# A change to a kernel

A Trainium2 kernel in raw Bass. Each change is traced through the code before it is run; then its result is given, and at the end why.

## The inputs

From the reference program:

~~~python
D_MODEL = 1024
BATCH = 1
SEQ = 256
DEPTH = 1
PLE_DIM = 256
EPS = 1e-6
RET_HEADS = 4
RET_DK = 128
RET_DV = 128
RET_CHUNK = 128
SWA_HEADS = 8
SWA_KV_HEADS = 2
SWA_GROUP = SWA_HEADS // SWA_KV_HEADS
SWA_HD = 64
WINDOW = 128
N_GROUPS = 4
EXPERTS_PER_GROUP = 8
N_EXPERTS = N_GROUPS * EXPERTS_PER_GROUP
EXPERT_FF = 256
TOP_K = 2
RET_QK = RET_HEADS * RET_DK
RET_V = RET_HEADS * RET_DV
SWA_Q = SWA_HEADS * SWA_HD
SWA_KV = SWA_KV_HEADS * SWA_HD
IN_SPLITS = (RET_QK, RET_QK, RET_V, RET_V, SWA_Q, SWA_KV, SWA_KV, D_MODEL, D_MODEL)
IN_WIDTH = sum(IN_SPLITS)
DEPTH_2 = 2
CTX_LEN = 256
GRID_W = 64
N_BRANCHES = 3
NA_HEADS = 8
NA_HEAD_DIM = 64
NA_WIDTH = NA_HEADS * NA_HEAD_DIM
NA_WIN_H = 8
NA_WIN_W = 16
GM_GROUPS = 4
GM_CHUNK = 128
GM_GROUP_DIM = 128
GM_WIDTH = GM_GROUPS * GM_GROUP_DIM
MLA_HEADS = 8
MLA_Q_RANK = 256
MLA_KV_RANK = 128
MLA_NOPE = 64
MLA_ROPE = 32
MLA_V = 64
MLA_QK = MLA_NOPE + MLA_ROPE
ROPE_AXIS_PAIRS = MLA_ROPE // 4
ROPE_THETA = 10000.0
def setup_inputs(seed=0):
    out = dict(first_inputs(seed))
    for name, value in second_inputs(seed + 1).items():
        if name != "x":
            out[name + "_2"] = value
    return out
def setup_inputs(seed=0):
    import zlib
    import numpy as np
    out = dict(_drawn_inputs(seed))
    spreads = {}
    factors = {'ret_gn_g': 3.67,
     'q_norm_g': 4.237,
     'k_norm_g': 4.325,
     'b_router_group': 3.081,
     'b_router_expert': 2.678,
     'ple_gate_norm_g': 8.0,
     'ple_norm_g': 6.32,
     'ctx_2': 3.168,
     'g_norm1_2': 8.0,
     'g_norm2_2': 5.313,
     'na_q_gain_2': 8.0,
     'na_k_gain_2': 8.0,
     'na_rpb_2': 43.308,
     'gm_ln_g_2': 8.0,
     'gm_ln_b_2': 8.0,
     'gm_b_s_2': 8.0,
     'mla_cq_gain_2': 8.0,
     'mla_ckv_gain_2': 8.0,
     'mla_w_uq_2': 2.936,
     'mla_q_gain_2': 8.0,
     'mla_k_gain_2': 8.0,
     'attn_sinks': 8.0}
    for name, (base, spread) in spreads.items():
        noise = np.random.default_rng([zlib.crc32(name.encode()), seed]).standard_normal(out[name].shape)
        drawn = base * np.exp(spread * noise) if base else spread * noise
        out[name] = jnp.asarray(drawn.astype(out[name].dtype))
    for name, factor in factors.items():
        out[name] = (out[name] * factor).astype(out[name].dtype)
    return out
~~~

## The kernel

This version passes the check below. Parts that the changes do not touch are left out, as marked.

~~~python
from contextlib import ExitStack
import numpy as np
import concourse.bass as bass
from concourse import mybir
F32 = mybir.dt.float32
F32R = mybir.dt.float32r
ALU = mybir.AluOpType
ACT = mybir.ActivationFunctionType
AX = mybir.AxisListType
P = 128
D = 1024
KD = D // P
S = 256
ST = S // P
# ... lines 15 to 18 left out
N_GROUPS, PER_GROUP, FF = 4, 8, 256
N_EXP = N_GROUPS * PER_GROUP
FT = FF // P
# ... lines 22 to 24 left out
MLA_H, MLA_QK, MLA_NOPE, MLA_ROPE, MLA_V = 8, 96, 64, 32, 64
# ... lines 26 to 40 left out
LC_G, LC_B, LC_WS, LC_BS, N_LC = 0, 512, 1024, 1536, 2048
RING = 3
SLOT = 2048
CHUNK = 1024
BUFS = 3
# ... lines 46 to 52 left out
MOD_TILES = 6 * KD
MOD_LATE = 14
MOD_EARLY = 2 * KD
# ... lines 56 to 69 stand in the diff
        self.block_at = {}
        self.block_end = {}
        self.tiles = []
# ... lines 73 to 158 left out
def norms_behind(l, name):
    first, n = {"q": (0, 4), "cq": (4, 2), "u": (6, 4 if l == 0 else 2)}[name]
# ... lines 161 to 165 left out
    at = lambda name, n=512: w[:, C1[name]:C1[name] + n]
# ... lines 167 to 198 left out
        at = lambda name, n=512: w[:, C2[name]:C2[name] + n]
# ... lines 200 to 238 left out
def program(nc, t, out):
    plan = make_plan(t)
    ctx = ExitStack()
    with ctx:
        def sb(name, shape, dtype=F32):
            return ctx.enter_context(nc.sbuf_tensor(name, shape, dtype))
        def views(name, shape, name_r, shape_r):
            place = ExitStack()
            whole = place.enter_context(nc.sbuf_tensor(name, shape, F32))
            place.close()
            return whole, sb(name_r, shape_r, F32R)
# ... lines 250 to 257 stand in the diff
        SQ = sb("SQ", [P, 2, 512])
        SCR, CR = views("SCR", [P, BUFS * 2 * CHUNK], "CR", [P, BUFS, 2, CHUNK])
        R = sb("R", [P, 2, 512])
        TMP = sb("TMP", [P, 2, 512])
        CST = sb("CST", [P, 3, P])
        VEC = sb("VEC", [P, N_VEC])
        LC = sb("LC", [P, N_LC])
        ROPE = sb("ROPE", [P, 2 * S + 2 * MLA_QK])
# ... lines 266 to 268 left out
        JUNK = sb("JUNK", [P, D])
        IDS = sb("IDS", [P, GROUPS_O], mybir.dt.int32)
# ... lines 271 to 290 left out
        PIN = cut(13568, 2, S)
# ... lines 292 to 302 left out
        SC = cut(14336, 2, D)
        ROWS = SQ[:, :, :].rearrange("p a (b n) -> p (a b) n", b=2)
        K0 = RET_H * 384 + SWA_H * 2 * P
        UPPER, SLOTS, LOCAL = BR[:, K0:K0 + P], BR[:, K0 + P:K0 + P + ROUNDS], BR[:, K0 + P + ROUNDS:K0 + P + ROUNDS + 1]
# ... lines 307 to 317 left out
        RX, at = {}, 0
        for name, n in (("logits", 36 * ST), ("equal", 8 * ST), ("best", ST), ("gmax", ST), ("m1", ST), ("m2", ST),
                        ("dist", ST), ("ratio", ST), ("gw", ST), ("s", ST), ("group", N_GROUPS * ST),
                        ("gsub", N_GROUPS * ST), ("gexp", N_GROUPS * ST), ("e8", 8 * ST), ("rest", 8 * ST),
                        ("first", 8 * ST), ("second", 8 * ST), ("in_group", 32 * ST)):
            RX[name] = TMP[:, 1, at:at + n]
            at += n
        PAST = RT[:, 608:608 + 32 * ENOUGH].rearrange("p (j e) -> p j e", j=ENOUGH)
        VALS, WSLOT = SM[:, 296:304].rearrange("p (v t) -> p v t", v=4), SM[:, 304:306]
# ... lines 327 to 332 stand in the diff
        PL = cut(0, KD, S)
        PLSQ = cut(2048, KD, S)
        loaded_in = sem("loaded_in")
# ... lines 336 to 351 left out
                                                 sem("probs_ready"))
        pt_ready, pt_copied, o_ready, o_stored = (sem("pt_ready"), sem("pt_copied"), sem("o_ready"),
# ... lines 354 to 361 stand in the diff
        masks_ready, ranks_ready, rows_ready, rows_copied, ids_ready = (
            sem("masks_ready"), sem("ranks_ready"), sem("rows_ready"), sem("rows_copied"), sem("overflow_ids_ready"))
        h_turned, h_copied = sem("h_turned"), sem("h_copied")
        gather_ready, gathered, slots_copied = sem("gather_ready"), sem("gathered"), sem("slots_copied")
# ... lines 366 to 378 left out
        mw_landed = [sem(f"w_mod_landed{i}") for i in range(2)]
# ... lines 380 to 383 left out
        def lens(l):
            T = 2 * S if l == 0 else S
            return dict(
# ... lines 387 to 389 left out
                MK=BR[:, :].rearrange("p (h n) -> p h n", h=MLA_H),
# ... lines 391 to 406 left out
        def chunk_views(i):
            b, k0, kn, c0, cn = plan.chunks[i]
            _, _, kt, cols = plan.blocks[b]
            src = ring[:, b % RING, 0:kt * cols].rearrange("p (k n) -> p k n", k=kt)[:, k0:k0 + kn, c0:c0 + cn]
            return [src] + [CR[:, i % BUFS, p, 0:kn * cn].rearrange("p (k n) -> p k n", k=kn) for p in range(2)]
# ... lines 412 to 429 stand in the diff
                eng.wait_ge(y_ready, 2 * b + 2)
            else:
# ... lines 432 to 440 stand in the diff
        def gathered_bank(g, dp):
            return PS[:, (3, 0, 1, 2)[dp], :] if g == 0 else XG
# ... lines 443 to 501 left out
        def _(sp):
            for dst, src in ((X[:, :, 0:S], t["xT"].rearrange("(k p) n -> p k n", p=P)),
                             (VEC[:, :], t["vec"]), (CST[:, :, :], t["cst"])):
                sp.dma_start(dst, src).then_inc(loaded_x, 16)
            def wait_used(n):
                kind, count = plan.block_end[plan.blocks[n][0]]
                sp.wait_ge(tile_ready if kind == "tile" else lo_done, count)
            def load_block(n, fresh=False):
                name, src, kt, cols = plan.blocks[n]
                if n >= RING and not fresh:
                    wait_used(n - RING)
                sp.dma_start(ring[:, n % RING, 0:kt * cols].rearrange("p (k n) -> p k n", k=kt),
                             src.rearrange("(k p) n -> p k n", p=P)).then_inc(landed[n % RING], 16)
            for n in range(RING):
# ... lines 516 to 523 stand in the diff
            after_router = plan.tile_at["router1"] + 1
            def load_expert_chunk(n):
                r, c = divmod(n, EXP_CHUNKS)
# ... lines 527 to 529 left out
                elif n < NW:
                    sp.wait_ge(tile_ready, after_router)
                    if n >= 4:
                        sp.wait_ge(h_turned, 2 * ST * (n - 3))
# ... lines 534 to 540 stand in the diff
            n0 = plan.n_before_moe
            for n in range(n0, plan.block_at["w_B0gv0"]):
                if n < n0 + RING:
                    wait_expert_used(sp, EXPERT_CHUNKS - NW + min(n % RING, 1))
                load_block(n, fresh=n < n0 + RING)
            sp.wait_ge(x_ready, 2 * KD)
            sp.dma_start(BR[:, :], t["na_bias"][0]).then_inc(bias_loaded, 16)
            for n in range(plan.block_at["w_B0gv0"], len(plan.blocks)):
                load_block(n)
            for k in range(0, KD, 2):
                sp.wait_ge(x_ready, X_UPDATES - KD + k + 2)
                sp.dma_start(out[k * P:k * P + 2 * P].rearrange("(k p) n -> p k n", p=P), X[:, k:k + 2, 0:S]
                             ).then_inc(stored, 16)
            sp.wait_ge(stored, 16 * KD // 2)
        @block.gpsimd
        def _(gp):
            def load_mod(l, n):
# ... lines 558 to 591 stand in the diff
                gp.dma_start(SCM[st], t["c_rows"][:, st * D:st * D + D]).then_inc(c_between, 16)
            gp.wait_ge(tile_ready, plan.tile_at["B0mix3"] + 1)
            for n in range(MOD_EARLY, MOD_TILES):
                load_mod(0, n)
            gp.wait_ge(tile_ready, plan.tile_at["B0out7"] + 1)
            gp.dma_start(BR[:, 2 * D:4 * D], t["c_rows"]).then_inc(c_again, 16)
            gp.wait_ge(mod_used, MOD_TILES)
            gp.dma_start(LC[:, :], t["lc"][1]).then_inc(lc_loaded, 16)
            for n in range(MOD_TILES):
                load_mod(1, n)
            gp.wait_ge(mod_used, 2 * MOD_TILES)
            gp.dma_start(BR[:, :], t["na_bias"][1]).then_inc(bias1_loaded, 16)
        @block.tensor
        def _(pe):
# ... lines 606 to 640 left out
            def fm3(tile, T, x=None):
                bank = open_tile(tile)
                W = split_weights()
# ... lines 644 to 649 left out
            def fm3_first(tiles, T):
                banks = [open_tile(tile) for tile in tiles]
                W = [split_weights() for _ in tiles]
# ... lines 653 to 659 left out
            def tm3(name, n, cols):
                banks = [open_tile(f"{name}{j}") for j in range(n)]
                for q in range(4):
                    W = split_weights()
# ... lines 664 to 673 left out
            def tm3_small(name, n, cols, bias=None):
                W = split_weights()
# ... lines 676 to 761 left out
            def merge(L, n, T):
                for b in range(n):
                    yh, yl = branch_parts(b, T)
                    for hf in range(2):
                        for j in range(4):
                            fm3(f"{L}gate{b}{hf}{j}", T)
                        for j in range(4):
                            bank = open_tile(f"{L}o{b}{hf}{j}")
                            if j % 2 == 0:
                                W = split_weights()
# ... lines 772 to 800 left out
                fm3(f"rk{j}", S)
            tm3("rv", ST, 512)
# ... lines 803 to 809 stand in the diff
                pe.matmul(bank[:, S:S + P], RK[:, hd, P:S], RQ[:, hd, P:S], start=True, stop=True
                          ).then_inc(tile_ready, 1)
# ... lines 812 to 836 left out
            W = split_weights()
# ... lines 838 to 847 left out
            for i in range(4 * ST):
                if i >= 2 * ST:
                    pe.wait_ge(h_copied, i - 2 * ST + 1)
                j, half = i // 2 % ST, i % 2
# ... lines 852 to 855 left out
                mm.then_inc(h_turned, 1)
# ... lines 857 to 866 left out
            def gather(g, dp):
# ... lines 868 to 880 left out
                mm.then_inc(gathered, 1)
            def gate_up(b):
                if b:
                    pe.wait_ge(hid_copied, b)
                for q in range(4):
# ... lines 886 to 898 stand in the diff
                for v in range(2):
                    for i in range(4):
# ... lines 901 to 904 left out
            def turn_hidden(b):
                pe.wait_ge(hid_done, b + 1)
                for f in range(FT):
                    mm = pe.transpose(GU[:, f * P:f * P + P], HID[:, b % 2, f * P:f * P + P], IDENT)
                mm.then_inc(hid_turned, 1)
            def down(b, half):
                if half == 0:
# ... lines 912 to 914 left out
                if b:
                    pe.wait_ge(y_lo, 2 * b - 1 + half)
                for f in range(FT):
# ... lines 918 to 930 stand in the diff
                pe.wait_ge(y_lo, 2 * b + 2)
                pe.wait_ge(scatter_ready, b + 1)
# ... lines 933 to 939 left out
            for b in range(ROUNDS):
# ... lines 941 to 954 left out
            W = weights("ple")
# ... lines 956 to 966 left out
            for l in range(2):
# ... lines 968 to 1021 left out
                for i in range(2 * MLA_H):
# ... lines 1023 to 1031 left out
                    src = b["MQ"][0:MLA_QK, i, 0:S] if i < MLA_H else b["MK"][0:MLA_QK, i - MLA_H, 0:S]
                    pe.matmul(bank[0:MLA_QK, 0:S], ROT, src, start=True, stop=True).then_inc(tile_ready, 1)
# ... lines 1034 to 1065 left out
        def _(act):
# ... lines 1067 to 1073 left out
            def step(ins):
                c["step"] += 1
                ins.then_inc(act_step, 1)
                act.wait_ge(act_step, c["step"])
            def split(name):
                while c["chunk"] < plan.split_by[plan.tile_at[name]]:
# ... lines 1080 to 1086 left out
                    src, hi, _ = chunk_views(i)
                    act.activation(hi, src, ACT.Copy).then_inc(hi_done, 1)
# ... lines 1089 to 1099 left out
            def norm_square(k, src, sq, x_tiles=None):
# ... lines 1101 to 1104 left out
                act.activation(sq(k), src(k), ACT.Square).then_inc(squares, 1)
# ... lines 1106 to 1110 left out
            def norm_high(T, shift=None, where=NS):
                for k in range(KD):
                    for st in range(T // S):
# ... lines 1114 to 1116 left out
                        if shift is None:
                            act.activation(HH[:, k, at], where[:, k, at], ACT.Copy).then_inc(norm_hi, 1)
# ... lines 1119 to 1121 left out
            def evacuate(name, dst, func=ACT.Copy, M=P, T=512):
                act.activation(dst, bank(name)[0:M, 0:T], func).then_inc(freed["act"], 1)
# ... lines 1124 to 1158 left out
            def merge(L, ys, Y, T):
# ... lines 1160 to 1164 left out
                for b in range(n):
                    for hf in range(2):
                        if L == "B0" and b == 0 and hf:
                            act.wait_ge(c_between, 32)
                            for st in range(2):
                                act.activation(SCM[st], SCM[st], ACT.Silu).then_inc(silu_between, 1)
# ... lines 1171 to 1187 left out
            norm("n_mix", KD, lambda k: X[:, k, 0:S], lambda k: NS[:, k, 0:S], S, 1.0 / D)
            norm_high(S)
            for j in range(4):
                evacuate(f"sq{j}", QK[:, j, :], T=S)
            for j in range(SWA_KV):
# ... lines 1193 to 1199 stand in the diff
            qk = QK.rearrange("p j n -> p (j n)")
            for j in range(4):
# ... lines 1202 to 1234 left out
            def turned(i):
                act.wait_ge(h_turned, i + 1)
# ... lines 1237 to 1250 left out
            def copy_slots(g, dp):
                act.wait_ge(gathered, 4 * g + dp + 1)
                act.activation(XS[:, g % 2, 2 * dp:2 * dp + 2, :].rearrange("p d n -> p (d n)"), gathered_bank(g, dp),
                               ACT.Copy).then_inc(slots_copied, 1)
            def y_high(b, half):
                act.wait_ge(y_ready, 2 * b + half + 1)
                act.activation(YHI[:, half * 512:half * 512 + 512], YB[half], ACT.Copy).then_inc(y_hi, 1)
            for dp in range(4):
                copy_slots(0, dp)
            for b in range(ROUNDS):
                nxt = b // 2 + 1
                wait_expert_used(act, EXP_CHUNKS * b + 3)
# ... lines 1263 to 1268 left out
                if 2 * nxt < ROUNDS:
                    copy_slots(nxt, 2 * (b % 2))
                y_high(b, 0)
                if 2 * nxt < ROUNDS:
                    copy_slots(nxt, 2 * (b % 2) + 1)
                y_high(b, 1)
            wait_expert_used(act, EXPERT_CHUNKS - 1)
            for j in range(8):
# ... lines 1277 to 1282 stand in the diff
            for j in range(8):
                if j == 2:
# ... lines 1285 to 1291 left out
                if j >= 2:
                    norm_square(j - 2, lambda k: X[:, k, :], lambda k: NS[:, k, :], lambda k: f"pleg{k}")
            for l in range(2):
# ... lines 1295 to 1333 left out
                act.activation(rs, rs, ACT.Exp, scale=-0.5).then_inc(gv_rstd, 1)
# ... lines 1335 to 1370 left out
                if l == 0:
                    act.wait_ge(c_again, 16)
                    act.activation(SC2, SC2, ACT.Silu).then_inc(silu_again, 1)
# ... lines 1374 to 1395 left out
        def _(dve):
# ... lines 1397 to 1404 left out
            def step(ins):
                c["step"] += 1
                ins.then_inc(dve_step, 1)
                dve.wait_ge(dve_step, c["step"])
            def split(name):
                while c["chunk"] < plan.split_by[plan.tile_at[name]]:
                    c["chunk"] += 1
                    dve.wait_ge(hi_done, c["chunk"])
                    src, hi, lo = chunk_views(c["chunk"] - 1)
                    dve.tensor_tensor(lo, src, hi, ALU.subtract).then_inc(lo_done, 1)
# ... lines 1415 to 1431 left out
            def norm(n, src, dst, T, gain, r=0):
                wait_rstd()
                for k in range(n):
                    dve.scalar_tensor_tensor(out=dst(k), in0=src(k), scalar=gain(k), in1=R[:, r, 0:T],
                                             op0=ALU.mult, op1=ALU.mult).then_inc(normed, 1)
                c["normed"] += n
            def norm_split(T, gain, shift=None, where=NS):
                wait_rstd()
                parts = [(st, k) for k in range(KD) for st in range(T // S)]
                def scale(st, k):
                    at = slice(st * S, st * S + S)
                    dve.scalar_tensor_tensor(out=where[:, k, at], in0=X[:, k, at], scalar=gain(st, k), in1=R[:, 0, at],
                                             op0=ALU.mult, op1=ALU.mult).then_inc(scaled, 1)
# ... lines 1445 to 1464 left out
            def attention(units):
                u0 = c["unit"]
                c["unit"] += len(units)
                def maxima(u):
# ... lines 1469 to 1472 left out
                    if x["sink"] is None:
                        dve.tensor_reduce(nm, s, AX.X, ALU.max, negate=True).then_inc(negmax, 1)
                        return
                    step(dve.tensor_reduce(m, s, AX.X, ALU.max))
                    dve.tensor_scalar(nm, m, x["sink"], -1.0, ALU.max, ALU.mult).then_inc(negmax, 1)
# ... lines 1478 to 1497 left out
            def merge(L, ys, Y, T):
# ... lines 1499 to 1504 left out
                for b in range(n):
# ... lines 1506 to 1515 left out
                    for hf in range(2):
# ... lines 1517 to 1521 left out
                        for j in range(4):
# ... lines 1523 to 1527 left out
                            dst = y if b == 0 else TMP[:, j % 2, 0:T]
                            dve.tensor_tensor(dst, SG[:, j, 0:T], ps, ALU.mult).then_inc(freed["dve"], 1)
# ... lines 1530 to 1544 left out
            def route():
# ... lines 1546 to 1572 left out
                first, second = tiles("first", PER_GROUP), tiles("second", PER_GROUP)
# ... lines 1574 to 1583 left out
                dve.tensor_tensor(BOTH, PICK[:, 0], PICK[:, 1], ALU.add).then_inc(masks_ready, 1)
# ... lines 1585 to 1593 left out
            def places():
# ... lines 1595 to 1609 left out
                step(dve.scalar_tensor_tensor(out=GAP, in0=GAP, scalar=float(LANE), in1=FAR, op0=ALU.mult, op1=ALU.add))
                rank = GU[:, 0:64].rearrange("p (t e) -> p t e", t=ST)
                def twice(x):
                    return x.rearrange("p (o e) -> p o e", o=1).broadcast_to([P, ST, N_EXP])
                step(dve.scalar_tensor_tensor(out=POS, in0=rank, scalar=LANE - 0.5, in1=twice(GAP), op0=ALU.is_gt,
                                              op1=ALU.mult))
                step(dve.tensor_tensor(PLACE, rank, twice(BASE), ALU.add))
                step(dve.tensor_tensor(POS, POS, PLACE, ALU.add))
                pos = POS.rearrange("p t (o e) -> p o t e", o=1).broadcast_to([P, 2, ST, N_EXP])
                step(dve.tensor_tensor(CHOSEN, PICK, pos, ALU.mult))
                step(dve.tensor_reduce(VALS[:, 0:2, :], CHOSEN, AX.X, ALU.add))
            def overflow_ids(upto):
                ends = upto.rearrange("p (o e) -> p o e", o=1).broadcast_to([P, GROUPS_O, N_EXP])
# ... lines 1623 to 1629 stand in the diff
                if g >= 2:
                    dve.wait_ge(gathered, 4 * (g - 2) + 4)
                for j in range(ST):
                    step(dve.tensor_scalar(TG, IOTA[:, g, :], VALS[:, 0, j:j + 1], None, ALU.is_equal))
                    ins = dve.scalar_tensor_tensor(out=GAT[:, g % 2, j, :], in0=IOTA[:, g, :], scalar=VALS[:, 1, j:j + 1],
                                                   in1=TG, op0=ALU.is_equal, op1=ALU.add)
# ... lines 1636 to 1638 left out
            def scatter_matrix(b):
# ... lines 1640 to 1650 left out
                dve.scalar_tensor_tensor(out=SCA[:, b % 2, :], in0=ROWS[:, 1, :], scalar=at, in1=TW[:, 1, :],
                                         op0=ALU.is_equal, op1=ALU.add).then_inc(scatter_ready, 1)
            steps = [[(n, st) for n in range(MOD_TILES) for st in range(2 if l == 0 or n < 2 * KD else 1)]
                     for l in range(2)]
            def modulate_next(l):
                if c["mod"][l] == len(steps[l]):
                    return
                n, st = steps[l][c["mod"][l]]
                early = l == 0 and n < MOD_EARLY
                c["mod"][l] += 1
                done = sum(c["mod"])
                if st == 0 and n == 0:
                    dve.wait_ge((silu_c, silu_again)[l], 1)
                if l == 0 and st == 0 and n == MOD_EARLY:
                    dve.wait_ge(silu_between, 2)
                if done > 1:
# ... lines 1667 to 1674 stand in the diff
                    dve.nop().then_inc(mod_used, 1)
            def modulation_bias(l, n0, n1):
                b0 = VEC_AT["bmod"][0] + MOD_TILES * l
                for st in range(2):
                    last = n1 if l == 0 or st == 0 else min(n1, 2 * KD)
# ... lines 1680 to 1685 stand in the diff
            split("n_mix")
            norm_split(S, lambda st, k: vec("mix_g", k))
            for j in range(4):
# ... lines 1689 to 1694 left out
            for i in range(3):
# ... lines 1696 to 1698 left out
                dve.scalar_tensor_tensor(out=x, in0=x, scalar=vec("qn_g" if i < 2 else "kn_g"), in1=R[:, 1 - i % 2, :],
                                         op0=ALU.mult, op1=ALU.mult).then_inc(hn_done, 1)
            c["hn"] = 3
            for name in four("rq") + four("rk") + ["rv0", "rv1"] + four("rg"):
# ... lines 1703 to 1709 stand in the diff
                if hd >= 2:
                    dve.wait_ge(tile_ready, plan.tile_at[f"ret_y{hd - 2}"] + 1)
                dve.tensor_tensor(RSM[:, hd % 2, :], BRET[:, hd, :], ps[:, 0:384], ALU.mult).then_inc(masked, 1)
# ... lines 1713 to 1715 left out
            for j in range(2):
                name = f"ret_mean{j}"
                at = slice(j * 512, j * 512 + 512)
                dve.scalar_tensor_tensor(out=yr[:, at], in0=bank(name), scalar=-1.0 / RET_D, in1=yr[:, at],
                                         op0=ALU.mult, op1=ALU.add).then_inc(freed["dve"], 1)
# ... lines 1721 to 1727 left out
            for hd in range(RET_H):
# ... lines 1729 to 1731 left out
                dve.scalar_tensor_tensor(out=YR[:, hd, :], in0=YR[:, hd, :], scalar=vec("ret_b", hd),
                                         in1=RG[:, hd, :], op0=ALU.add, op1=ALU.mult).then_inc(ret_done, 1)
            YA = BR[:, 0:KD * S].rearrange("p (k n) -> p k n", k=KD)
            merge("A", [YR, YS], YA, S)
            for j in range(KD):
                name = f"Aout{j}"
                dve.tensor_tensor(X[:, j, 0:S], X[:, j, 0:S], bank(name)[:, 0:S], ALU.add).then_inc(freed["dve"], 1)
# ... lines 1739 to 1755 left out
            def y_rest(b, half):
                dve.wait_ge(y_hi, 2 * b + half + 1)
                at = slice(half * 512, half * 512 + 512)
                dve.tensor_tensor(YLO[:, at], YB[half], YHI[:, at], ALU.subtract).then_inc(y_lo, 1)
            for b in range(ROUNDS):
                dve.wait_ge(silu_done, b + 1)
                dve.scalar_tensor_tensor(out=HID[:, b % 2, :], in0=HID[:, b % 2, :], scalar=WSLOT[:, b % 2:b % 2 + 1],
                                         in1=GU[:, S:2 * S], op0=ALU.mult, op1=ALU.mult).then_inc(hid_done, 1)
# ... lines 1764 to 1771 left out
            dve.wait_ge(scattered, ROUNDS)
            for d in range(KD):
                dve.tensor_tensor(X[:, d, 0:S], X[:, d, 0:S], acc(d), ALU.add).then_inc(x_ready, 1)
# ... lines 1775 to 1781 left out
            for j in range(KD):
                split(f"pleg{j}")
                dve.wait_ge(freed["act"], plan.freed[f"pleg{j}"][1])
                dve.tensor_tensor(TMP[:, j % 2, 0:S], SG[:, j % 4, 0:S], PL[:, j, :], ALU.mult).then_inc(gate_used, 1)
                dve.wait_ge(gate_used, j + 1)
                dve.tensor_tensor(X[:, j, 0:S], X[:, j, 0:S], TMP[:, j % 2, 0:S], ALU.add).then_inc(x_ready, 1)
# ... lines 1788 to 1793 left out
            def gains(l, n):
                g, tile = ((f"g1_{l}", 8), (f"g2_{l}", 32))[n]
                at = VEC_AT[g][0]
                for s in range(2 if n == 0 or l == 0 else 1):
                    step(dve.scalar_tensor_tensor(out=MA[:, n, s, :], in0=MOD[:, l, tile:tile + KD, s], scalar=1.0,
                                                  in1=VEC[:, at:at + KD], op0=ALU.add, op1=ALU.mult))
            assert c["mod"][0] == 2 * MOD_EARLY
# ... lines 1801 to 1806 stand in the diff
                def residual(name, j, tile, last=True):
                    for s in range(T // S):
                        at = slice(s * S, s * S + S)
                        ins = dve.scalar_tensor_tensor(out=X[:, j, at], in0=bank(name)[:, at],
                                                       scalar=MOD[:, l, tile + j, s:s + 1], in1=X[:, j, at],
                                                       op0=ALU.mult, op1=ALU.add)
# ... lines 1813 to 1872 left out
                for q_ in range(T // P):
                    u = b["U"][:, :, q_ * P:q_ * P + P]
                    ps = bank(f"{L}mix{q_}").rearrange("p (g n) -> p g n", g=GM_G)
                    dve.tensor_tensor(u, u, ps, ALU.mult).then_inc(freed["dve"], 1)
# ... lines 1877 to 1881 left out
                def scale(i):
# ... lines 1883 to 1889 left out
                    else:
                        dve.scalar_tensor_tensor(out=head(i), in0=bank(name)[0:MLA_QK, :], scalar=gain, in1=KRG,
                                                 op0=ALU.mult, op1=ALU.add).then_inc(freed["dve"], 1)
                def rotate(i):
# ... lines 1894 to 1897 left out
                    dve.tensor_tensor(tmp, SIN, bank(name)[0:MLA_QK, 0:S], ALU.mult).then_inc(freed["dve"], 1)
# ... lines 1899 to 1902 left out
                    dve.tensor_tensor(x[:, 0:Ti], x[:, 0:Ti], R[0:MLA_QK, i % 2, 0:Ti], ALU.mult).then_inc(ml_done, 1)
                dve.wait_ge(rope_key, l + 1)
                dve.tensor_scalar(KRG, KRB, vec(f"mk_{l}")[0:MLA_QK], None, ALU.mult).then_inc(rope_key_scaled, 1)
# ... lines 1906 to 1929 left out
                def up(g):
# ... lines 1931 to 1935 left out
                    for j in range(GT):
# ... lines 1937 to 1942 left out
                        dve.tensor_tensor(SQ[:, j % 2, 0:T], relu, relu, ALU.mult).then_inc(hid_sq, 1)
# ... lines 1944 to 1963 left out
                if l == 0:
                    dve.wait_ge(mod_step, sum(c["mod"]))
# ... lines 1966 to 1971 left out
def constants():
# ... lines 1973 to 1982 left out
    ret = np.concatenate([ret, ret[:, :, 0:P]], axis=2).reshape(P, -1)
    rel = j[:, None] + P - np.arange(2 * P)[None, :]
    slopes = np.exp2(-8.0 * np.arange(1, SWA_H + 1) / SWA_H)
    swa = np.where(((rel >= 0) & (rel < P))[:, None, :], -slopes[None, :, None] * rel[:, None, :], NEG)
# ... lines 1987 to 1993 stand in the diff
             rows(LANE * np.arange(1, ENOUGH + 1) + 0.5, P)]
    iota = rows(slots.T.reshape(-1), P).astype(f)
    mask1 = np.concatenate([ret, swa.reshape(P, -1), upper] + table, axis=1).astype(f)
    tok = np.arange(S)
    freqs = (f(10000.0) ** (-np.arange(8, dtype=f) / f(8))).astype(f)
    rope = np.zeros((P, 2 * S + 2 * MLA_QK), f)
    rope[:, 0:S] = 1.0
    for axis, place in enumerate((tok // GRID_W, tok % GRID_W)):
        ang = place.astype(f)[None, :] * freqs[:, None]
        for half in range(2):
            r = MLA_NOPE + 16 * axis + 8 * half
            rope[r:r + 8, 0:S] = np.cos(ang)
            rope[r:r + 8, S:2 * S] = np.sin(ang)
# ... lines 2007 to 2020 left out
def layout(i):
    f = np.float32
    i = {k: np.asarray(v) for k, v in i.items()}
    cst, mask1, iota, rope = constants()
# ... lines 2025 to 2037 left out
    vec.append(cols(i["b_mod_2"].reshape(-1)))
    ukv = i["mla_w_ukv_2"].reshape(2, P, MLA_H, MLA_NOPE + MLA_V)
    nope = np.concatenate([ukv[..., :MLA_NOPE], np.zeros((2, P, MLA_H, MLA_ROPE), f)], axis=3)
    ukv = np.concatenate([nope.reshape(2, P, -1), ukv[..., MLA_NOPE:].reshape(2, P, -1)], axis=2)
    lc = np.stack([np.concatenate([rows(i["gm_ln_g_2"][l], P), rows(i["gm_ln_b_2"][l], P),
                                   i["gm_w_s_2"][l].transpose(2, 0, 1).reshape(P, -1),
                                   rows(i["gm_b_s_2"][l], P)], axis=1) for l in range(2)])
# ... lines 2045 to 2050 stand in the diff
        w_in=i["w_in"][0],
        w_sk=np.concatenate([i["w_in"][0][:, C1["sk"] + 64 * (j // 2):C1["sk"] + 64 * (j // 2) + 64]
                             for j in range(4)], axis=1), w_ret_o=i["w_ret_o"][0], w_swa_o=i["w_swa_o"][0], w_out=i["w_out"][0],
        w_r=np.concatenate([i["w_router_group"][0], i["w_router_expert"][0]], axis=1),
        b_r=np.concatenate([i["b_router_group"][0], i["b_router_expert"][0]])[None],
        w_exp=w_exp, w_ple=i["w_ple"][0],
        w_ple_gate=i["w_ple_gate"][0],
        w_mod=i["w_mod_2"].transpose(0, 2, 1).reshape(2 * MOD_TILES, P, D),
# ... lines 2059 to 2073 left out
~~~

## The check

Each version is built for the chip and then run in the instruction-level simulator with its race detector on. The run must end, and the outputs must be finite and agree with the reference within bounds. A version can fail by a data race, a semaphore race, a deadlock, NaN or inf, wrong values, a read of memory that it has not written, or a refusal by the build. The simulator fills memory that was never written with NaN and refuses most reads of bytes that still belong to an earlier tile.

## Change 1, to the kernel above

~~~diff
--- before.py
+++ after.py
@@ -56,14 +56,17 @@
 LANE = 32
 LANES = P // LANE
 ROUNDS = 12
-FULL = 8
+TWO = (2, 5, 8, 11)
 GROUPS_O = 16
 ENOUGH = (S - 1) // LANE
 EXP_CHUNKS = 6
 NW = EXP_CHUNKS
 OW = 3
 def experts_of(r):
-    return list(range(3 * r, 3 * r + 3)) if r < FULL else list(range(FULL + 2 * r, FULL + 2 * r + 2))
+    first = 3 * r - sum(x < r for x in TWO)
+    return list(range(first, first + 2 + (r not in TWO)))
+def overflow_of(r):
+    return [ROUNDS + TWO.index(r), r] if r in TWO else [r]
 class Plan:
     def __init__(self):
         self.blocks = []
@@ -250,8 +253,8 @@
         def sem(name):
             return ctx.enter_context(nc.semaphore(name))
         X = sb("X", [P, KD, 2 * S])
-        HHF, HH = views("HHF", [P, 2 * SLOT], "HH", [P, KD, 2 * S])
-        HLF, HL = views("HLF", [P, 2 * SLOT], "HL", [P, KD, 2 * S])
+        HXW, HX = views("HXW", [P, 4 * SLOT], "HX", [P, 2, KD, 2 * S])
+        HHF, HLF, HH, HL = HXW[:, 0:2 * SLOT], HXW[:, 2 * SLOT:4 * SLOT], HX[:, 0, :, :], HX[:, 1, :, :]
         ring = sb("ring", [P, RING, SLOT])
         A, AR = views("A", [P, 16384], "AR", [P, 16384])
         BR = sb("BR", [P, 4096])
@@ -327,6 +330,7 @@
         BELOW = TMP[:, 1, :].rearrange("p (j e) -> p j e", j=GROUPS_O)
         COUNT = RT[:, 1008:1008 + GROUPS_O]
         MW = LC[:, :].rearrange("p (b n) -> p b n", b=2)
+        MW0 = [X[:, 4 * b:4 * b + 4, S:2 * S] for b in range(2)]
         MW2 = BR[:, 0:2 * D].rearrange("p (b n) -> p b n", b=2)
         SC2 = BR[:, 2 * D:4 * D].rearrange("p (s n) -> p s n", s=2)
         SCM = [x[:, :, :].rearrange("p a n -> p (a n)") for x in (SQ, R)]
@@ -354,8 +358,9 @@
                                                   sem("o_stored"))
         branch_hi, branch_split = sem("branch_high"), sem("branch_split")
         merged, merged_hi, merged_split = sem("merged"), sem("merged_high"), sem("merged_split")
-        over_landed = [sem(f"overflow_chunk_landed{i}") for i in range(OW)]
-        more_landed = [sem(f"more_overflow_landed{i}") for i in range(NW)]
+        over_landed = [sem(f"overflow_pair_landed{i}") for i in range(OW)]
+        more_landed = [sem(f"more_overflow_landed{i}") for i in range(NW // 2)]
+        loaded_ctx = sem("loaded_ctx")
         iota_loaded = sem("iota_loaded")
         moe_landed = [sem(f"expert_chunk_landed{i}") for i in range(NW)]
         moe_used = sem("expert_chunk_used")
@@ -412,18 +417,18 @@
         EXPERT_CHUNKS = EXP_CHUNKS * ROUNDS
         def expert_slot(n):
             c = n % NW
-            whole = (ring[:, :, :].rearrange("p a n -> p (a n)") if c < 2 else SCR[:, :] if c < 4 else
-                     HHF[:, :] if c == 4 else HLF[:, :])
-            at = 3 * CHUNK * (c % 2 if c < 4 else 0)
-            return whole[:, at:at + 3 * CHUNK].rearrange("p (e n) -> p e n", e=3)
-        def over_slot(n):
-            s = n % OW
-            if s < 2:
-                return BR[:, s * CHUNK:s * CHUNK + CHUNK]
-            return TMP[:, :, :].rearrange("p a n -> p (a n)")
-        def lane_weights(n):
-            W = expert_slot(n)
-            return [W[:, 0, :], W[:, 1, :], W[:, 2, :], over_slot(n)]
+            at = 3 * CHUNK * (c % 2)
+            return base_pair(n // 2)[:, at:at + 3 * CHUNK].rearrange("p (e n) -> p e n", e=3)
+        def base_pair(m):
+            return (ring[:, :, :].rearrange("p a n -> p (a n)"), SCR[:, :], HXW[:, 0:6 * CHUNK])[m % (NW // 2)]
+        def over_pair(m):
+            return (BR[:, 0:2 * CHUNK], LC[:, :], HXW[:, 6 * CHUNK:8 * CHUNK])[m % OW]
+        def base_lanes(n):
+            return slice(0, 3) if n // EXP_CHUNKS not in TWO else slice(1, 3) if n % 2 else slice(0, 2)
+        def lane_weights(n, at):
+            W, O = expert_slot(n), over_pair(n // 2)[:, n % 2 * CHUNK + at:n % 2 * CHUNK + at + 512]
+            order = (1, 2, 0) if n // EXP_CHUNKS in TWO and n % 2 else (0, 1, 2)
+            return [W[:, e, at:at + 512] for e in order] + [O]
         def wait_expert_used(eng, n):
             b, c = divmod(n, EXP_CHUNKS)
             if c == EXP_CHUNKS - 1:
@@ -432,9 +437,11 @@
                 eng.wait_ge(moe_used, (EXP_CHUNKS - 1) * b + c + 1)
         def wait_landed(eng, n):
             eng.wait_ge(moe_landed[n % NW], 16 * (n // NW + 1))
-            eng.wait_ge(over_landed[n % OW], 16 * (n // OW + 1))
-            if n // EXP_CHUNKS >= FULL:
-                eng.wait_ge(more_landed[n % NW], 16 * (n // NW - FULL + 1))
+            r, m = n // EXP_CHUNKS, n // 2
+            if n % 2 == 0:
+                eng.wait_ge(over_landed[m % OW], 16 * (m // OW + 1))
+                if r in TWO:
+                    eng.wait_ge(more_landed[m % (NW // 2)], 16 * (TWO.index(r) + 1))
         def acc(d):
             return PS[:, 4 + d // 2, (d % 2) * S:(d % 2) * S + S]
         GU, XG, YB = PS[:, 0, :], PS[:, 1, :], [PS[:, 2, :], PS[:, 3, :]]
@@ -516,8 +523,7 @@
                 load_block(n)
             for dst, src in ((BR[:, 0:t["mask1"].shape[1]], t["mask1"]), (SM[0:1, 256:256 + 36], t["b_r"]),
                              (A[:, 14336:14336 + 2 * D], t["c_rows"]),
-                             (X[:, :, S:2 * S], t["ctxT"].rearrange("(k p) n -> p k n", p=P)),
-                             (ROPE[:, :], t["rope"]), (PIN, t["pT"].rearrange("(k p) n -> p k n", p=P))):
+                                                          (ROPE[:, :], t["rope"]), (PIN, t["pT"].rearrange("(k p) n -> p k n", p=P))):
                 sp.dma_start(dst, src).then_inc(loaded_in, 16)
             for n in range(RING, plan.n_before_moe):
                 load_block(n)
@@ -534,7 +540,8 @@
                 else:
                     wait_expert_used(sp, n - NW)
                 e = experts_of(r)
-                sp.dma_start(expert_slot(n)[:, 0:len(e), :], t["w_exp"][e[0]:e[-1] + 1, c].rearrange("e p n -> p e n")
+                sp.dma_start(expert_slot(n)[:, base_lanes(n), :],
+                             t["w_exp"][e[0]:e[-1] + 1, c // 2, :, c % 2].rearrange("e p n -> p e n")
                              ).then_inc(moe_landed[n % NW], 16)
             for n in range(EXPERT_CHUNKS):
                 load_expert_chunk(n)
@@ -558,34 +565,40 @@
                 i = MOD_TILES * l + n
                 if n >= 2 and (l, n - 2) not in ((0, MOD_EARLY - 2), (0, MOD_EARLY - 1)):
                     gp.wait_ge(mod_used, i - 1)
-                gp.dma_start((MW, MW2)[l][:, n % 2, :], t["w_mod"][i]).then_inc(mw_landed[n % 2], 16)
-            rows_of = t["w_exp"].rearrange("e c p n -> (e c p) n")
-            def load_overflow(n, j, dst, landed_at):
+                early = l == 0 and n < MOD_EARLY
+                dst = MW0[n % 2] if early else (MW, MW2)[l][:, n % 2, :]
+                src = t["w_mod"][i].rearrange("p (k n) -> p k n", n=S) if early else t["w_mod"][i]
+                gp.dma_start(dst, src).then_inc(mw_landed[n % 2], 16)
+            rows_of = t["w_exp"].rearrange("e c p h n -> (e c p) (h n)")
+            def load_overflow(m, j, dst, landed_at):
                 gp.indirect_dma_start(
                     out=dst, out_offset=None, in_=rows_of,
                     in_offset=bass.IndirectOffsetOnAxis(ap=IDS[:, j:j + 1], axis=0),
-                    element_offset=(n % EXP_CHUNKS) * P * CHUNK,
-                    bounds_check=(N_EXP - 1) * EXP_CHUNKS * P + P - 1, oob_is_err=False).then_inc(landed_at, 16)
+                    element_offset=(m % (EXP_CHUNKS // 2)) * P * 2 * CHUNK,
+                    bounds_check=(N_EXP - 1) * EXP_CHUNKS // 2 * P + P - 1, oob_is_err=False).then_inc(landed_at, 16)
             def overflow():
                 gp.wait_ge(ids_ready, 1)
-                for n in range(EXPERT_CHUNKS):
-                    if n == 6 * EXP_CHUNKS:
-                        for m in range(MOD_LATE, MOD_EARLY):
-                            load_mod(0, m)
-                    r = n // EXP_CHUNKS
-                    if n == OW - 1:
-                        gp.wait_ge(gathered, 4)
-                    if n >= OW:
-                        wait_expert_used(gp, n - OW)
-                    load_overflow(n, r, over_slot(n), over_landed[n % OW])
-                    if r >= FULL:
-                        wait_expert_used(gp, n - NW)
-                        load_overflow(n, r + ROUNDS - FULL, expert_slot(n)[:, 2, :], more_landed[n % NW])
+                for m in range(EXPERT_CHUNKS // 2):
+                    if 2 * m == 6 * EXP_CHUNKS:
+                        for n in range(MOD_LATE, MOD_EARLY):
+                            load_mod(0, n)
+                    r = 2 * m // EXP_CHUNKS
+                    groups = overflow_of(r)
+                    if m == OW - 1:
+                        gp.wait_ge(h_turned, 4 * ST)
+                    if m >= OW:
+                        wait_expert_used(gp, 2 * (m - OW) + 1)
+                    load_overflow(m, groups[-1], over_pair(m), over_landed[m % OW])
+                    if r in TWO:
+                        load_overflow(m, groups[0], base_pair(m)[:, 2 * CHUNK:4 * CHUNK],
+                                      more_landed[m % (NW // 2)])
             gp.wait_ge(tile_ready, plan.tile_at["sq3"] + 1)
             for n in range(MOD_LATE):
                 load_mod(0, n)
             overflow()
+            wait_expert_used(gp, EXPERT_CHUNKS - 1)
             gp.wait_ge(mod_used, MOD_EARLY)
+            gp.dma_start(X[:, :, S:2 * S], t["ctxT"].rearrange("(k p) n -> p k n", p=P)).then_inc(loaded_ctx, 16)
             gp.dma_start(LC[:, :], t["lc"][0]).then_inc(lc_loaded, 16)
             gp.wait_ge(ml_done, 2 * MLA_H)
             for st in range(2):
@@ -803,7 +816,7 @@
             for j in range(4):
                 fm3(f"rg{j}", S)
             next_phase()
-            pe.wait_ge(loaded_in, 16 * 6)
+            pe.wait_ge(loaded_in, 16 * 5)
             def ret_scores(hd):
                 bank = open_tile(f"ret_s{hd}")
                 pe.matmul(bank[:, 0:S], RK[:, hd, 0:P], RQ[:, hd, :], start=True, stop=True)
@@ -886,13 +899,13 @@
                     pe.wait_ge(slots_copied, 4 * (b // 2) + max(q + 1, 2))
                     n = EXP_CHUNKS * b + q
                     wait_landed(pe, n)
-                    W = lane_weights(n)
                     for kk in range(2):
                         k = 2 * q + kk
+                        W = lane_weights(n, kk * 512)
                         for h in range(LANES):
                             at = (b % 2) * P + h * LANE
                             mm = pe.matmul(GU[h * LANE:h * LANE + LANE, :], XS[:, (b // 2) % 2, k, at:at + LANE],
-                                           W[h][:, kk * 512:kk * 512 + 512], start=(k == 0), stop=(k == KD - 1),
+                                           W[h], start=(k == 0), stop=(k == KD - 1),
                                            tile_position=(0, h * LANE))
                     mm.then_inc(moe_used, 1)
             def token_rows():
@@ -918,13 +931,13 @@
                     n = EXP_CHUNKS * b + 4 + f
                     if half == 0:
                         wait_landed(pe, n)
-                    W = lane_weights(n)
+                    W = lane_weights(n, half * 512)
                     if half and f == FT - 1:
                         mm.then_inc(moe_used, 1)
                     for h in range(LANES):
                         mm = pe.matmul(YB[half][h * LANE:h * LANE + LANE, :],
                                        HIDT[:, b % 2, f * P + h * LANE:f * P + h * LANE + LANE],
-                                       W[h][:, half * 512:half * 512 + 512], start=(f == 0), stop=(f == FT - 1),
+                                       W[h], start=(f == 0), stop=(f == FT - 1),
                                        tile_position=(0, h * LANE))
                 mm.then_inc(y_ready, 1)
             def scatter(b):
@@ -1193,7 +1206,7 @@
                 evacuate(f"sk{j}", QK[:, 4 + j, :], T=S)
             for j in range(ST):
                 evacuate(f"sv{j}", SV[:, j, :], T=P)
-            act.wait_ge(loaded_in, 16 * 6)
+            act.wait_ge(loaded_in, 16 * 5)
             act.activation(SC, SC, ACT.Silu).then_inc(silu_c, 1)
             ln_exp()
             act.wait_ge(freed["act"], plan.freed[f"sk{SWA_KV - 1}"][1])
@@ -1277,6 +1290,7 @@
                 evacuate(f"ple{j}", PL[:, j, :], T=S)
             norm("n_pleg", KD, lambda k: X[:, k, 0:S], lambda k: NS[:, k, 0:S], S, 1.0 / D, lambda k: "ple7")
             norm_high(S)
+            act.wait_ge(loaded_ctx, 16)
             act.wait_ge(freed["act"], plan.freed["ple7"][1])
             for k in range(KD):
                 act.activation(PLSQ[:, k, :], PL[:, k, :], ACT.Square).then_inc(squares, 1)
@@ -1623,7 +1637,7 @@
                 nth = NTH.rearrange("p (j o) -> p j o", o=1).broadcast_to([P, GROUPS_O, N_EXP])
                 step(dve.tensor_tensor(BELOW, ends, nth, ALU.is_le))
                 step(dve.tensor_reduce(COUNT, BELOW, AX.X, ALU.add))
-                dve.tensor_scalar(IDS[:, :], COUNT, float(EXP_CHUNKS * P), LOCAL, ALU.mult, ALU.add).then_inc(ids_ready, 1)
+                dve.tensor_scalar(IDS[:, :], COUNT, float(EXP_CHUNKS // 2 * P), LOCAL, ALU.mult, ALU.add).then_inc(ids_ready, 1)
             def gather_matrix(g):
                 if g:
                     dve.wait_ge(gather_ready, g)
@@ -1667,8 +1681,10 @@
                     dve.wait_ge(mod_step, done - 1)
                 if st == 0:
                     dve.wait_ge(mw_landed[n % 2], 16 * (MOD_TILES // 2 * l + n // 2 + 1))
-                dve.tensor_tensor_reduce(out=JUNK[:, :], in0=(MW, MW2)[l][:, n % 2, :], in1=SC2[:, st, :] if l else SC[:, st, :] if early else SCM[st], scale=1.0,
-                                         scalar=0.0, op0=ALU.mult, op1=ALU.add,
+                w, x, out = (MW, MW2)[l][:, n % 2, :], SC2[:, st, :] if l else SCM[st], JUNK[:, :]
+                if early:
+                    w, x, out = MW0[n % 2], *(a.rearrange("p (k n) -> p k n", n=S) for a in (SC[:, st, :], out))
+                dve.tensor_tensor_reduce(out=out, in0=w, in1=x, scale=1.0, scalar=0.0, op0=ALU.mult, op1=ALU.add,
                                          accum_out=MOD[:, l, n, st:st + 1]).then_inc(mod_step, 1)
                 if c["mod"][l] == len(steps[l]) or steps[l][c["mod"][l]][0] > n:
                     dve.wait_ge(mod_step, done)
@@ -1680,6 +1696,7 @@
                     if n0 < last:
                         step(dve.tensor_tensor(MOD[:, l, n0:last, st], MOD[:, l, n0:last, st],
                                                VEC[:, b0 + n0:b0 + last], ALU.add))
+            step(dve.memset(LC[:, :], 0.0))
             dve.wait_ge(loaded_x, 48)
             for name, dim in (("qn_g", SWA_D), ("naq_0", NA_D), ("naq_1", NA_D), ("mq_0", MLA_QK), ("mq_1", MLA_QK)):
                 step(dve.tensor_scalar(vec(name), vec(name), dim ** -0.5, None, ALU.mult))
@@ -1703,7 +1720,7 @@
                 split(name)
                 modulate_next(0)
             next_phase()
-            dve.wait_ge(loaded_in, 16 * 6)
+            dve.wait_ge(loaded_in, 16 * 5)
             for hd in range(RET_H):
                 name = f"ret_s{hd}"
                 ps = bank(name)
@@ -1801,6 +1818,7 @@
             dve.wait_ge(mod_step, c["mod"][0])
             modulation_bias(0, 0, 2 * KD)
             gains(0, 0)
+            dve.wait_ge(loaded_ctx, 16)
             for l in range(2):
                 L, b = f"B{l}", lens(l)
                 T = b["T"]
@@ -1987,7 +2005,7 @@
     upper = j[:, None] < j[None, :]
     slots = np.zeros((P, ROUNDS))
     for r in range(ROUNDS):
-        groups = experts_of(r) + [N_EXP + r + ROUNDS - FULL] * (r >= FULL) + [N_EXP + r]
+        groups = experts_of(r) + [N_EXP + j for j in overflow_of(r)]
         slots[:, r] = (LANE * np.array(groups)[:, None] + np.arange(LANE)[None, :]).reshape(P)
     e = LANE * np.arange(N_EXP)
     table = [slots, j[:, None], rows(e, P), rows(LANE * N_EXP - LANE - e, P), rows(np.arange(GROUPS_O), P),
@@ -2045,6 +2063,7 @@
     gate_up = np.concatenate([i["w_exp_gate"][0], i["w_exp_up"][0]], axis=2).reshape(N_EXP, 4, 2, P, 2 * FF)
     gate_up = gate_up.transpose(0, 1, 3, 2, 4).reshape(N_EXP, 4, P, 4 * FF)
     w_exp = np.concatenate([gate_up, i["w_exp_down"][0].reshape(N_EXP, FT, P, D)], axis=1)
+    w_exp = w_exp.reshape(N_EXP, EXP_CHUNKS // 2, 2, P, CHUNK).transpose(0, 1, 3, 2, 4)
     return dict(
         xT=i["x"][0].T, ctxT=i["ctx_2"][0].T, pT=i["p"][0, 0].T, vec=np.concatenate(vec, axis=1), cst=cst,
         rope=rope, mask1=mask1, iota=iota, lc=lc, na_bias=np.stack([window_bias(i["na_rpb_2"][l]) for l in range(2)]),
~~~

### Trace

1. The hunks, in order.
- `FULL` goes; `TWO = (2, 5, 8, 11)`, a new `experts_of` and `overflow_of` come.
- HH/HL (F32R) become halves of one `HX`, with F32 alias `HXW` of 8192 columns.
- `MW0` is two 4x256 pieces of `X[:, :, S:2S]`.
- `more_landed` drops to 3 semaphores; `loaded_ctx` is new.
- Slot helpers: `base_pair`, `over_pair`, `base_lanes`, `lane_weights(n, at)`, `wait_landed`.
- SP: the ctxT load leaves, and the expert source is re-indexed.
- Pool: early modulation goes to `MW0`, overflow arrives in pairs, ctx is loaded late.
- PE, ACT, DVE: `16 * 5`, new weight views, ctx waits, the LC memset, 3-D operands, the `IDS` factor.
- Host: slots table and `w_exp` layout.

2. Do the experts cover 0..31? r=0 gives first 0, length 3: 0,1,2. r=2 gives 6,7. r=3 gives 9-1=8: 8,9,10. r=6 gives 16,17,18. r=11 gives 33-3=30: 30,31. Eight rounds of three and four of two make 32. Overflow groups are 0..11 as lane 3, and 12..15 as lane 2 of rounds 2, 5, 8, 11. The host table appends `[N_EXP + j for j in overflow_of(r)]`, so round 5 has lanes 15, 16... check: first = 15-1 = 14, so experts 14, 15, then groups 13 and 5. Four entries, which fits the reshape to P.

3. Do the weight lanes match? In a TWO round an even n puts its experts at 0:2048 of the pair; `base_lanes` for odd n is `slice(1, 3)`, so 3072+1024 = 4096:6144. The pair overflow writes 2048:4096: h=0 at 2048:3072 is slot 2 of even n, h=1 at 3072:4096 is slot 0 of odd n. The order `(1, 2, 0)` for odd n reads expert, expert, overflow. `groups[0]` is 12+index into that place and `groups[-1]` is r into `over_pair`. This agrees with step 2.

4. Addresses of the gather. Host `w_exp` becomes [32, 3, P, 2, 1024]. A row of `rows_of` is 2048 elements and its index is e*384 + c*128 + p. `IDS` = COUNT*384 + LOCAL, and the offset is (m%3)*128*2048 elements, exactly c rows of 128. The bound 31*6//2*128+127 = 12031 is the largest index with c=0; COUNT=32 gives 12288 or more and is skipped. The SP source `[e, c // 2, :, c % 2]` leaves e, p, n, a legal rearrangement.

5. Landing waits. PE at n=0 waits `over_landed[0]` 16; at n=4, m=2, `over_landed[2]` 16; at n=12, m=6, `over_landed[0]` 48 and `more_landed[0]` 16; at n=70, m=35, 16*12 and `more_landed[2]` 64. Pool puts m=35 on slots 2 and 2, the twelfth and fourth increments. Odd n takes only the `moe_landed` wait; the same PE stream has already waited for its pair. Could two DMAs in flight share a semaphore? Each reissue waits `wait_expert_used(gp, 2 * (m - OW) + 1)`, and PE used that chunk only after the full count.

6. Reuse of the base slots. For m=6 Pool waits for chunk 7 used (pair 3, the same ring); that covers both halves of 2048:4096. SP at n=12 writes 0:2048 and waits for chunk 6; at n=13 it writes 4096:6144 and waits for chunk 7. No bytes overlap. At n=18, SP writes 0:3072 after chunk 12 is used, including lane 2, whose gather PE waited for. Closed by these waits.

7. First use of HXW. n=4 writes HXW 0:3072, inside HH, after `h_turned` 4; n=5 writes 3072:6144, across HH and HL, after 8. `i // 2 % ST` makes i=0..3 one pass over both token tiles and 4..7 the second. The old slots put n=4 in all of HH on that same count, so the HH pass is first. Pool's m=2 writes 6144:8192, in HL, after `gp.wait_ge(h_turned, 4 * ST)` = 8. The router matmuls precede these transposes, and PE matmuls complete in program order.

8. Never-written bytes: a skipped gather leaves its place as it was. BR held masks and YA. LC gets `dve.memset(LC[:, :], 0.0)`, ordered before `ids_ready`. HXW 6144:8192 is HL for k=4..7, of which the norms with T=S write only columns 0:256 of each 512. Would NaN enter? Only if m=2 is skipped, that is if no expert has more than 32 of the 512 picks. With router biases scaled by 3.081 and 2.678 and a mean of 16 per expert, group 0 very probably exists; m=2 then fills all 2048 columns, and later skips retain finite weights. This stays a small risk. The third base lanes were filled in rounds 0 and 1, before round 2 can skip.

9. Early modulation into X. `MW0[b]` is [P, 4, 256], with source, SC row and JUNK all viewed as 4x256, in the same order, 1024 products. The right-hand `out` is the local assigned the line before. All inputs are in SBUF from partition 0. Reload n waits `mod_used` i-1, raised after `mod_step` is waited. X's load and residual adds in this phase use 0:S only, so no overlap appears.

10. The ctx load. Pool waits `mod_used` 16, then writes `X[:, :, S:2 * S]`. Is there a cycle? ACT stops after the n_pleg high parts, so DVE must have finished 32 modulation steps before anything needing a pleg tile. Fourteen calls are seen in the rq..rg loop; the rest lie in lines left out. Tiles 14 and 15 are loaded when Pool's loop comes to round 6, so their four steps need calls in the later rounds or the ple tiles. A call only in the pleg loop would hang, but no printed line shows one: its visible body has none.

11. `loaded_in`. The remaining tuple has mask1, b_r, c_rows, rope, pT: five transfers, 80. The PE, ACT and DVE waits are all now 80. LC's first `lc` load follows `wait_expert_used(gp, EXPERT_CHUNKS - 1)`, so the last PE read of `over_pair` 1 is past.

12. After the experts: `wait_expert_used(sp, 66 + min(n % RING, 1))` lets ring slot 0 (0:2048) go after chunk 66, and slots 1 and 2 after chunk 67. Slot 1 is 2048:4096, the round-11 overflow place, whose second half is read by chunk 67: covered. ACT's wait for chunk 71 guards SCR and the rewriting of HH.

13. Space and build: HX equals the old HH plus HL, and nothing else in SBUF grows. Semaphores fall by three and rise by one. HH and HL are now slices, indexed as before in every printed use. Matmul weights are still F32 views of 512 columns.

14. Weighing: no certain fault appears. The riskiest new access is PE's read of HXW 6144:8192 when overflow groups are absent; the round-0 gather into it, waited through `over_landed[m % OW]`, closes it for these inputs. The unseen placement of the last modulation steps against the ctx wait remains second. The forecast is a pass.

Verdict before the run: it passes the check (chance of passing: 77 in 100).

### Result

The version produced NaN or inf.

~~~text
NonfiniteError: HXW has 32768 nan elements, 50%
~~~

## Why change 1 failed

Another version passed the same check. Against the failing version:

~~~diff
--- before.py
+++ after.py
@@ -1697,6 +1697,7 @@
                         step(dve.tensor_tensor(MOD[:, l, n0:last, st], MOD[:, l, n0:last, st],
                                                VEC[:, b0 + n0:b0 + last], ALU.add))
             step(dve.memset(LC[:, :], 0.0))
+            step(dve.memset(HXW[:, 6 * CHUNK:8 * CHUNK], 0.0))
             dve.wait_ge(loaded_x, 48)
             for name, dim in (("qn_g", SWA_D), ("naq_0", NA_D), ("naq_1", NA_D), ("mq_0", MLA_QK), ("mq_1", MLA_QK)):
                 step(dve.tensor_scalar(vec(name), vec(name), dim ** -0.5, None, ALU.mult))
~~~

The message fits one operand. A full-height read of 512 columns has 65536 elements, and 32768 NaN is 256 columns on 128 partitions. `over_pair` now gives `HXW[:, 6 * CHUNK:8 * CHUNK]`, which is HL for k=4..7. Earlier norms with T = S write only columns 0:256 of each 512, so 256:512 is never written.

The gather into that place is skipped when its group does not exist. COUNT is then 32 and the row index at least 32*384 = 12288, above the bound 12031, with `oob_is_err=False`. The semaphore still rises, and PE reads `W[h]`, likely first at n=4 (m=2). The message names neither the instruction nor the chunk. The rule is the simulator's: unwritten memory is NaN.

`step(dve.memset(HXW[:, 6 * CHUNK:8 * CHUNK], 0.0))` cures it: the bytes are defined, and later norms overwrite only with finite values. The passing kernel kept overflow chunks in BR and TMP, already written, and HH and HL took base chunks whose three lanes are always loaded in round 0; overflow reached their third lane only from round 8 on, over those bytes.

On a chip (not run) the columns hold leftovers. Finite ones would meet zero activations in an empty lane, while NaN or inf would spread through the product. The harm is unclear.

The trace in hindsight. Step 8 stood at the fault and let it go. It found the unwritten 256 columns and the condition, then wrote "group 0 very probably exists; m=2 then fills all 2048 columns". That rested on a guess about how the router spreads its picks. The same step gave a mean of 16 picks per expert against a LANE of 32, so an empty overflow was an ordinary case.

The code treats it as ordinary too: `bounds_check=...` with `oob_is_err=False` lets a gather write nothing, and the change adds `step(dve.memset(LC[:, :], 0.0))` for another of the three overflow places. BR has earlier contents and LC has the memset; `HXW[:, 6 * CHUNK:8 * CHUNK]` has neither in full.

Step 14 named this read as the riskiest and closed it with the wait on `over_landed[m % OW]`. That wait shows that the DMA completed, not that it wrote anything. The recounted semaphore values, row indices, lane orders and reuse waits in steps 2 to 6 hold. Step 7 misstates the old slot: `whole[:, at:at + 3 * CHUNK]` put n=4 in columns 0:3072 of HH, not in all of it; its order of first use does not suffer, since the new n=4 takes the same columns on the same count.

To carry over. When a change moves the destination of an indirect DMA with `oob_is_err=False`, check that every byte of the new place is written beforehand on the path where the gather is skipped; a completed semaphore does not prove a write.
